# A change to a kernel

A Trainium2 kernel in Tile for eight cores. Each change is traced through the code before it is run; then its result is given, and at the end why.

## The inputs

From the reference program:

~~~python
D_MODEL = 1024
BATCH = 1
SEQ = 256
DEPTH = 2
HEAD_DIM = 64
D_MIX = D_MODEL
GROUP_W = D_MIX // 4
N_HEADS_A = GROUP_W // HEAD_DIM
N_HEADS_B = GROUP_W // HEAD_DIM
N_GROUPS_C = 4
N_GROUPS_D = 4
MOBA_BLOCK = 256
MOBA_TOPK = 3
QBLOCK = 128
ROPE_THETA = 500000.0
ROPE_DIM = HEAD_DIM // 4
SGU_CHUNK = 128
POOL_WINDOWS = (2, 4, 8, 16)
D_FF = 2816
CONV_WIDTH = 3
DN_ALPHA = (2 * DEPTH) ** 0.25
DN_BETA = (8 * DEPTH) ** -0.25
LN_EPS = 1e-5
IN_SIZES = (GROUP_W, GROUP_W, GROUP_W, GROUP_W, GROUP_W, GROUP_W, N_HEADS_B, GROUP_W, GROUP_W, GROUP_W)
IN_SPLITS = tuple(int(s) for s in np.cumsum(IN_SIZES)[:-1])
N_IN = int(sum(IN_SIZES))
kernel_name = "hybrid_moba_fox_sgu_pool_block"
_drawn_inputs = setup_float32
def setup_float32(seed: int = 0) -> dict:
    key = jax.random.key(0)
    ks = jax.random.split(key, 20)
    L = DEPTH
    nrm = jax.random.normal
    f32 = jnp.float32
    ch = GROUP_W // N_GROUPS_D
    return {
        'x': nrm(ks[0], (BATCH, SEQ, D_MODEL), f32),
        'w_in': nrm(ks[1], (L, D_MODEL, N_IN), f32) * D_MODEL ** -0.5,
        'b_forget': 3.0 + 0.1 * nrm(ks[2], (L, N_HEADS_B), f32),
        'sgu_ln_g': 1.0 + 0.05 * nrm(ks[3], (L, GROUP_W), f32),
        'sgu_ln_b': 0.02 * nrm(ks[4], (L, GROUP_W), f32),
        'sgu_w': nrm(ks[5], (L, N_GROUPS_C, SGU_CHUNK, SGU_CHUNK), f32) * SGU_CHUNK ** -0.5,
        'sgu_b': 1.0 + 0.1 * nrm(ks[6], (L, N_GROUPS_C, SGU_CHUNK), f32),
        'pool_w': nrm(ks[7], (L, N_GROUPS_D, ch, ch), f32) * ch ** -0.5,
        'pool_scale': 1.0 + 0.1 * nrm(ks[8], (L, GROUP_W), f32),
        'w_o': nrm(ks[9], (L, D_MIX, D_MODEL), f32) * D_MIX ** -0.5 * DN_BETA,
        'ln1_g': 1.0 + 0.05 * nrm(ks[10], (L, D_MODEL), f32),
        'ln1_b': 0.02 * nrm(ks[11], (L, D_MODEL), f32),
        'w_up': nrm(ks[12], (L, D_MODEL, 2 * D_FF), f32) * D_MODEL ** -0.5,
        'conv_w': nrm(ks[13], (L, CONV_WIDTH, 2 * D_FF), f32) * CONV_WIDTH ** -0.5,
        'conv_b': 0.02 * nrm(ks[14], (L, 2 * D_FF), f32),
        'w_down': nrm(ks[15], (L, D_FF, D_MODEL), f32) * D_FF ** -0.5 * DN_BETA,
        'ln2_g': 1.0 + 0.05 * nrm(ks[16], (L, D_MODEL), f32),
        'ln2_b': 0.02 * nrm(ks[17], (L, D_MODEL), f32),
    }
def setup_float32(seed=0):
    import zlib
    import numpy as np
    out = dict(_drawn_inputs(seed))
    spreads = {}
    factors = {'b_forget': 64.0,
     'sgu_ln_g': 8.0,
     'sgu_ln_b': 33.377,
     'sgu_b': 3.328,
     'pool_scale': 2.709,
     'conv_b': 6.606}
    for name, (base, spread) in spreads.items():
        noise = np.random.default_rng([zlib.crc32(name.encode()), seed]).standard_normal(out[name].shape)
        drawn = base * np.exp(spread * noise) if base else spread * noise
        out[name] = __import__('jax').numpy.asarray(drawn.astype(out[name].dtype))
    for name, factor in factors.items():
        out[name] = (out[name] * factor).astype(out[name].dtype)
    return out
def setup_inputs():
    return {k: jnp.asarray(v).astype(jnp.bfloat16) for k, v in setup_float32(0).items()}
~~~

## The kernel

This version passes the check below. Parts that the changes do not touch are left out, as marked.

~~~python
import numpy as np
import ml_dtypes
import concourse.bass as bass
from concourse import mybir
BF = mybir.dt.bfloat16
F32 = mybir.dt.float32
ACT = mybir.ActivationFunctionType
ALU = mybir.AluOpType
AX = mybir.AxisListType
CORES = ("core_a", "core_b", "hbm")
GROUPS = [list(range(8))]
ALPHA = float(4 ** 0.25)
# ... lines 13 to 18 stand in the diff
def input_shard_spec():
    return {
        "w_o": (None, None, CORES),
        "w_down": (None, None, CORES),
    }
def _constants():
# ... lines 25 to 30 left out
    pools, rows = [], []
# ... lines 32 to 35 left out
    for c in range(8):
# ... lines 37 to 39 left out
        pools.append(np.concatenate([band[:128], band[128:, 128:]], axis=1))
# ... lines 41 to 48 left out
        cs = np.concatenate([cc, ss], axis=1)
        cs = np.stack([cs * 0.125, cs], axis=1)
        cs = cs.reshape(2, 128, 64).transpose(1, 0, 2).reshape(128, 128)
        ex = np.tile(np.array([[flag, -0.5, 0.125, 1.0]], np.float32), (128, 1))
        rows.append(np.concatenate([cs, ex], axis=1))
    return shared, np.stack(pools).astype(bf), np.stack(rows).astype(np.float32)
def kernel(tc, ins, outs):
    nc = tc.nc
    out = outs[0]
    V, S, T, P = nc.vector, nc.scalar, nc.tensor, nc.gpsimd
    shared_np, pool_np, core_np = _constants()
    shared_d = nc.inline_tensor(shared_np, name="c_shared")
    pool_d = nc.inline_tensor(pool_np, name="c_pool")
    core_d = nc.inline_tensor(core_np, name="c_core")
    with (
# ... lines 64 to 67 left out
        tc.psum_pool(name="pbig", bufs=4) as pb,
        tc.psum_pool(name="ptr", bufs=2) as pt,
        tc.psum_pool(name="psm", bufs=1) as psm,
        tc.psum_pool(name="pdm", bufs=1) as pdm,
    ):
# ... lines 73 to 78 left out
        bufs = yT + z1 + z2 + aT[0] + aT[1] + sr
        with tc.manual_schedule(), tc.collective(replica_groups=GROUPS, shared_outs=[b[:] for b in bufs], sems=32) as cc:
            ld = nc.sync.dma_start
            la = nc.scalar.dma_start
            def after(dma, target, why="order"):
                tc.add_manual_dep(
                    dma.ins,
                    target.ins.name,
                    mybir.DependencyInfo(mybir.DependencyClass.Sync, mybir.DependencyReason.DATA),
                    reason=why,
                )
            apid = nc.scalar.partition_id()
# ... lines 91 to 93 left out
            ld(out=x_nat[:, 0], in_=ins["x"][0, 0:128])
            ld(out=idt[:], in_=shared_d[:, 0:128])
            ld(out=x_nat[:, 1], in_=ins["x"][0, 128:256])
            ident = idt[:]
            pid = nc.sync.partition_id()
# ... lines 99 to 105 stand in the diff
                    T.matmul(dm[:], lhsT=warm_t[:, 0:128], rhs=warm_t[:], start=True, stop=True)
            c32 = pid * 32
            grp = pid // 2
            qoff = pid * 64 + (pid // 4) * 512
            hb = pid % 4
            W = [wp.tile([128, 8, NW], BF, name=f"w_in{l}") for l in range(2)]
# ... lines 112 to 133 stand in the diff
                wo = ins["w_o"][l]
                return [
                    ld(out=w[0:64], in_=wo[0:512].rearrange("(r p) n -> p r n", p=64)),
                    ld(out=w[64:96], in_=wo[512:768].rearrange("(r p) n -> p r n", p=32)),
                    ld(out=w[96:128], in_=wo[768:1024].rearrange("(r p) n -> p r n", p=32)),
                ]
            def load_up(l):
                w = Wu[l]
                wu = ins["w_up"][l].rearrange("(r p) n -> p r n", p=128)
                return [
                    ld(out=w[:, q : q + 4, g * CH : (g + 1) * CH], in_=wu[:, q : q + 4, bass.ds(pid * CH + g * 2816, CH)])
                    for g in range(2)
                    for q in (0, 4)
                ]
            def load_down(l):
                w = Wd[l]
                wd = ins["w_down"][l].rearrange("(r c) n -> c r n", c=CH)
                return [ld(out=w[0:n, :, j], in_=wd[128 * j : 128 * j + n]) for j, n in enumerate(JW)]
# ... lines 152 to 159 stand in the diff
            flag = core[:, 128:129]
            mhalf = core[:, 129:130]
            qsc = core[:, 130:132]
            cr = cp.tile([8, 2, CH], BF, name="cr")
            vr = cp.tile([64, 128], BF, name="vr")
# ... lines 165 to 169 left out
            sh = cp.tile([128, 512], BF, name="sh")
            mask = sh[:, 0:128]
            U2 = sh[:, 128:384]
            upper = sh[:, 384:512]
# ... lines 174 to 179 left out
            agrp = apid // 2
            la(out=bsr[:], in_=ins["sgu_b"][:, bass.ds(agrp, 1)].rearrange("l g t -> g l t"))
            la(
                out=pw[:],
                in_=ins["pool_w"].rearrange("l g c d -> c l g d")[:, :, bass.ds(agrp, 1), bass.ds((apid % 2) * 32, 32)].rearrange("c l g d -> c l (g d)"),
            )
            la(out=psh[:], in_=ins["pool_scale"][:, bass.ds(apid * 32, 32)].rearrange("l c -> c l"))
            for k, o, n in (("conv_w", 0, 6), ("conv_b", 6, 2)):
                src = ins[k].rearrange("l t c -> (l t) c") if n == 6 else ins[k]
# ... lines 189 to 200 stand in the diff
                sem_i[0] += 1
                inc = cc.remote_dma_broadcast_einops(dst, src, remote_sem=s, repeat=pat)
                cc.wait_inc(s, inc, acquire=[dst])
            ones = cp.tile([128, 32], BF, name="ones")
            P.memset(ones[:], 1.0)
# ... lines 206 to 208 left out
            warm(11)
            xT = cp.tile([128, 8, 256], BF, name="xT")
            for i in range(2):
                p = pt.tile([128, 8, 128], BF, tag="tr", name="xtp")
# ... lines 213 to 215 left out
                warm(1)
            V.tensor_copy(out=bfb[:], in_=bfh[:])
            warm(4)
            xa = [cp.tile([128, 256], BF, name=f"xa{n}") for n in range(4)]
            VT = cp.tile([128, 64], BF, name="VT")
            own = cp.tile([128, 4, 2], F32, name="own")
            owna = cp.tile([128, 4, 2], F32, name="owna")
            CV = cp.tile([128, 3, 16], F32, name="CV")
# ... lines 224 to 230 stand in the diff
                V.tensor_tensor(out=wT[:], in0=sgt["p"][:], in1=upper.unsqueeze(1).to_broadcast([128, 2, 128]), op=ALU.mult)
            def prep_vt():
                sgt["v"] = pt.tile([128, 64], BF, tag="tr", name="vtp")
                T.transpose(sgt["v"][:], vr[:], ident[0:64, 0:64])
            def prep_conv():
                p = sgt["c"] = pb.tile([128, 512], F32, tag="big", name="cvp")[:, 0:24].bitcast(BF).rearrange("p (j n) -> p j n", j=3)
# ... lines 237 to 239 left out
            def prep():
                V.tensor_scalar(out=xa[0][:].unsqueeze(1), in0=xT[:, bass.ds(vpid, 1)], scalar1=ALPHA, scalar2=None, op0=ALU.mult)
                V.tensor_copy(out=own[:].unsqueeze(3), in_=VT[:].rearrange("p (n l r) -> p n l r", n=4, l=2)[:, :, :, bass.ds(vpid, 1)])
                mark = V.tensor_scalar(out=owna[:], in0=own[:], scalar1=ALPHA, scalar2=None, op0=ALU.mult)
                V.tensor_copy(out=CV[:, 0:2], in_=sgt["c"][:, 0:2])
                V.tensor_copy(out=CV[0:96, 2], in_=sgt["c"][0:96, 2])
# ... lines 246 to 251 left out
            def make_diag(l, js, e):
                res = []
                for j, g in sorted(PE_CONV):
                    for t in range(3):
# ... lines 256 to 259 left out
                        if e is S:
                            res.append(S.activation(out=d[0:n, 0:n], in_=ident[0:n, 0:n], func=ACT.Copy, scale=conv_p(j, g, l, t)))
                        else:
                            res.append(V.tensor_scalar(out=d[0:n, 0:n], in0=ident[0:n, 0:n], scalar1=conv_p(j, g, l, t), scalar2=None, op0=ALU.mult))
                        dg[l, j, g, t] = d
                return res
            fill = []
            def filler(n):
                for _ in range(n):
                    if fill:
                        fill.pop(0)()
                    else:
                        warm(1)
            def flush():
                while fill:
                    fill.pop(0)()
            def srow_part(o, w, a, n, base, l, late=False):
                gb = VT[:, base : base + 32].rearrange("p (t l r) -> p t l r", t=2, l=2)
                hold = {}
                def evac():
                    S.copy(out=o[:, a : a + n], in_=hold["p"][:])
                def step(r):
                    def go():
                        if r == 0:
                            hold["p"] = pb.tile([2, n], F32, tag="big", name="srp")
                        T.matmul(hold["p"][:], lhsT=gb[:, :, l, r], rhs=w[:, r, a : a + n], start=(r == 0), stop=(r == 7))
                        if r == 7 and not late:
                            evac()
                    return go
                fill.extend(step(r) for r in range(8))
                return evac
# ... lines 291 to 326 left out
                    stp = psm.tile([128, 2, 3], F32, tag="sm", name="stp")
# ... lines 328 to 336 left out
            def stats(n):
# ... lines 338 to 345 left out
                rs = kp.tile([128, 2], F32, name="rs")
                S.activation(out=rs[:], in_=lv[:], func=ACT.Exp, scale=-0.5)
                sb = kp.tile([128, 2, 6], BF, name="sb")
                S.activation(out=sb[:, :, 1], in_=lv[:], func=ACT.Exp, scale=0.5)
                V.tensor_copy(out=sb[:, :, 0], in_=red[:, :, 0])
                V.tensor_copy(out=sb[:, :, 2], in_=rs[:])
                V.tensor_tensor(out=sb[:, :, 4], in0=red[:, :, 0], in1=rs[:], op=ALU.mult)
                V.tensor_tensor(out=sb[:, :, 3], in0=rs[:], in1=sb[:, :, 2], op=ALU.subtract)
                return rs, sb
            def rows(sb, on_act):
                p = pt.tile([2, 256], F32, tag="tr", name="rowp")
                for i in range(2):
                    T.matmul(p[:, i * 128 : (i + 1) * 128], lhsT=sb[:, i, 0:2], rhs=ident, start=True, stop=True)
                o = kp.tile([2, 256], BF, name="rows")
                (S.copy if on_act else V.tensor_copy)(out=o[:], in_=p[:])
                return o
            def bcast_r(sb, on_act):
                p = psm.tile([128, 256], F32, tag="sm", name="bcp")
                for i in range(2):
                    h = slice(i * 128, (i + 1) * 128)
                    for q in range(2):
                        T.matmul(p[:, h], lhsT=sb[:, i, 2 + q : 3 + q].to_broadcast([128, 128]), rhs=ident, start=(q == 0), stop=(q == 1))
                rb = kp.tile([128, 256], F32, name="rb")
                (S.copy if on_act else V.tensor_copy)(out=rb[:], in_=p[:])
                return rb
            def bcast_m(sb):
                p = pt.tile([128, 256], F32, tag="tr", name="bcm")
                for i in range(2):
                    T.matmul(p[:, i * 128 : (i + 1) * 128], lhsT=sb[:, i, 4:5].to_broadcast([128, 128]), rhs=ident, start=True, stop=True)
                nb = kp.tile([128, 256], F32, name="nb")
                S.copy(out=nb[:], in_=p[:])
                return nb
            def residual(n, l, rb, nb, e=P):
                t = kp.tile([128, 256], F32, name="xt1")
                e.tensor_tensor(out=t[:], in0=zc[n][:], in1=rb[:], op=ALU.mult)
                t2 = kp.tile([128, 256], F32, name="xt2")
                e.tensor_tensor(out=t2[:], in0=t[:], in1=nb[:], op=ALU.add)
                gi = 0 if n % 2 == 0 else 2
                e.tensor_scalar(out=xa[n + 1][:], in0=t2[:], scalar1=owna[:, gi, l : l + 1], scalar2=owna[:, gi + 1, l : l + 1], op0=ALU.mult, op1=ALU.add)
            late = {}
            sIn = cp.tile([2, NW], BF, name="sIn")
            sU = [cp.tile([2, 2 * CH], BF, name=f"sU{l}") for l in range(2)]
# ... lines 388 to 395 stand in the diff
                f = kp.tile([128, 2], F32, name="f")
                vdb = kp.tile([128, 2, 128], BF, name="vdb")
                qkb = kp.tile([128, 2, 2, 64], BF, name="qkb")
                qkT = kp.tile([64, 2, 256], BF, name="qkT")
                bs = kp.tile([128, 2, 6], F32, name="bs")
# ... lines 401 to 411 left out
                def zmm(t, i, o, a, b, rr=range(8)):
                    for r in rr:
                        mm = T.matmul(t[i][:, o : o + b - a], lhsT=xin[:, r, half[i]], rhs=w[:, r, a:b], start=(r == 0), stop=(r == 7 and l == 0))
                    return mm
                def zcorr(t, i, o, a, b):
# ... lines 417 to 424 stand in the diff
                    V.scalar_tensor_tensor(out=lf[:], in0=f[:], scalar=0.0, in1=lg[:], op0=ALU.min, op1=ALU.subtract)
                    V.tensor_scalar(out=lh[:, 0], in0=lf[:], scalar1=flag, scalar2=None, op0=ALU.mult)
                    if p is not None:
                        qk_evac(0, p)
                    V.scalar_tensor_tensor(out=lh[:, 1], in0=lf[:], scalar=flag, in1=lh[:, 0], op0=ALU.mult, op1=ALU.subtract)
# ... lines 430 to 437 stand in the diff
                    for i in range(2):
                        V.bn_aggr(out=mv[:, i], in_=bs[:, i])
                    V.tensor_scalar(out=ve[:], in0=mv[:, :, 1], scalar1=EPS, scalar2=None, op0=ALU.add)
                    P.tensor_tensor(out=rv[:], in0=ve[:], in1=mhalf.to_broadcast([128, 2]), op=ALU.pow)
                def gate_norm2():
                    own_c = bass.ds((gpid % 2) * 32, 32)
                    for i in range(2):
                        P.tensor_scalar(out=vh[:, i], in0=gt[:, i, own_c], scalar1=mv[:, i, 0:1], scalar2=rv[:, i : i + 1], op0=ALU.subtract, op1=ALU.mult)
# ... lines 446 to 452 stand in the diff
                    V.tensor_tensor(out=t2[:, :, 0:8], in0=qk[:, :, 8:16], in1=cst[:, i, :, 16:24], op=ALU.mult)
                    V.tensor_tensor(out=t2[:, :, 8:16], in0=qk[:, :, 0:8], in1=cst[:, i, :, 24:32], op=ALU.mult)
                    V.tensor_tensor(out=qkb[:, i, :, 16:64], in0=qk[:, :, 16:64], in1=qk_s[i].unsqueeze(2).to_broadcast([128, 2, 48]), op=ALU.mult)
                    V.tensor_tensor(out=qkb[:, i, :, 0:16], in0=t1[:], in1=t2[:], op=ALU.add)
                def qk_trans(i):
                    qkp = pt.tile([64, 2, 128], BF, tag="tr", name="qkp")
                    for h in range(2):
                        T.transpose(qkp[:, h], qkb[:, i, h], ident)
                    return qkp
                def qk_evac(i, qkp, eng=V.tensor_copy):
                    eng(out=qkT[:, :, half[i]], in_=qkp[:])
                def vd(i):
                    src = za[i][:, NC : NC + 128]
                    if l:
                        V.tensor_scalar(out=vdb[:, i], in0=src, scalar1=r1[i], scalar2=None, op0=ALU.mult)
                    else:
                        S.copy(out=vdb[:, i], in_=src)
                cst, qk_s, r1 = cs, [qsc, qsc], [1.0, 1.0]
                uT = kp.tile([32, 256], BF, name="uT")
# ... lines 472 to 474 left out
                sm = kp.tile([128, 2], F32, name="sm")
                yd = kp.tile([32, 256], BF, name="yd")
                yc = kp.tile([32, 256], BF, name="yc")
                rc = kp.tile([128, 2], F32, name="rc")
                prT = kp.tile([128, 384], BF, name="prT")
                ya = kp.tile([64, 256], BF, name="ya")
                rng = ((0, 128), (128, 384))
                ps = {}
                def u_trans():
                    ps["u"] = psm.tile([32, 2, 128], BF, tag="sm", name="up_")
                    for i in range(2):
                        T.transpose(ps["u"][:, i], gt[:, i, 64:96], ident)
                def u_evac():
                    S.copy(out=uT[:], in_=ps["u"][:].rearrange("p a b -> p (a b)"))
                def score_tiles():
                    ps[1] = pb.tile([128, 512], F32, tag="big", name="S1")[:, 0:256]
                    ps[0] = pb.tile([128, 512], F32, tag="big", name="S0")[:, 0:128]
                def bias1():
                    S1 = ps[1]
                    T.matmul(S1, lhsT=lh[:, 0, 0:1].to_broadcast([128, 128]), rhs=U2, start=True, stop=False)
                    T.matmul(S1, lhsT=lh[:, 1, 0:1].to_broadcast([128, 128]), rhs=U2, start=False, stop=False)
                    T.matmul(S1[:, 128:256], lhsT=ident, rhs=mask, start=False, stop=False)
                    for n in range(2):
                        T.matmul(S1[:, 128:256], lhsT=lh[:, n, 1:2].to_broadcast([128, 128]), rhs=U2[:, 0:128], start=False, stop=False)
                def bias0():
                    S0 = ps[0]
                    T.matmul(S0, lhsT=ident, rhs=mask, start=True, stop=False)
                    for n in range(2):
                        T.matmul(S0, lhsT=lh[:, n, 0:1].to_broadcast([128, 128]), rhs=U2[:, 0:128], start=False, stop=False)
                def qk(i):
                    n = 128 * (i + 1)
                    T.matmul(ps[i], lhsT=qkT[:, 0, half[i]], rhs=qkT[:, 1, 0:n], start=False, stop=True)
                def rmax(i):
                    V.tensor_reduce(out=nm[:, i : i + 1], in_=ps[i], axis=AX.X, op=ALU.max, negate=True)
                def expo(i):
                    a, b = rng[i]
                    S.activation(out=pr[:, a:b], in_=ps[i], func=ACT.Exp, bias=nm[:, i : i + 1], scale=1.0, accum_out=sm[:, i : i + 1])
                def norm(i):
                    a, b = rng[i]
                    V.reciprocal(out=rc[:, i : i + 1], in_=sm[:, i : i + 1])
                    V.tensor_scalar(out=pr[:, a:b], in0=pr[:, a:b], scalar1=rc[:, i : i + 1], scalar2=None, op0=ALU.mult)
                def ptrans_t(i):
                    a, b = rng[i]
                    pp = ps["p", i] = pt.tile([128, 256], BF, tag="tr", name="pp")
                    for q in range(i + 1):
                        T.transpose(pp[:, 128 * q : 128 * q + 128], pr[:, a + 128 * q : a + 128 * q + 128], ident)
                def ptrans_v(i):
                    a, b = rng[i]
                    V.tensor_copy(out=prT[:, a:b], in_=ps["p", i][:, 0 : b - a])
                def attend(i):
                    a, b = rng[i]
# ... lines 526 to 540 stand in the diff
                def gate_mm():
                    mp = ps["m"] = psm.tile([32, 2, 128], F32, tag="sm", name="mp")
                    T.matmul(mp[:], lhsT=ones[0:1, 0:32], rhs=bsr[:, l].unsqueeze(1).to_broadcast([1, 2, 128]), start=True, stop=False)
# ... lines 544 to 624 stand in the diff
                    forget_b(qkp[0])
                    qk_evac(1, qkp[1])
                    score_tiles()
                    bias1()
                    bias0()
                    qk(1)
                    qk(0)
                    gate_bn(0)
                    gate_bn(1)
# ... lines 634 to 679 stand in the diff
                if l == 0:
                    prep()
                    after(load_in(1, (1, 2), nc.sync, pid)[0], make_diag(0, (0, 1), V)[2])
                    filler(8)
                    make_diag(0, (2,), S)
                zps = [pb.tile([128, 512], F32, tag="big", name="zo")[:, 0:128] for i in range(2)]
                def mm(i):
                    for r in range(8):
                        T.matmul(zps[i], lhsT=Wo[l][:, r], rhs=yT[l][:, r, half[i]], start=(r == 0), stop=False)
                    T.matmul(zps[i], lhsT=ident, rhs=xa[2 * l][:, half[i]], start=False, stop=True)
                post(zps, 2 * l, l, z1[l], mm, (1, 0), (5, 0))
                filler(1)
            def ffn(l):
                zin = z1[l]
                wu = Wu[l]
                hp = [pb.tile([128, 2, 256], F32, tag="big", name=f"hp{j}") for j in range(2)]
                hp2 = [pb.tile([128, 512], F32, tag="big", name=f"hp2{i}")[:, 0:256].rearrange("p (g t) -> p g t", g=2) for i in range(2)]
                ac = [kp.tile([128, 256], BF, name=f"ac{j}") for j in range(3)]
                hs = [[kp.tile([128, 256], BF, name=f"hs{g}") for g in range(2)] for j in range(3)]
                def up(j, g, r, h):
                    o = slice(g * CH + 128 * j, g * CH + 128 * j + JW[j])
# ... lines 701 to 704 left out
                def corr(j, i=None):
                    for g in range(2):
                        o = slice(g * CH + 128 * j, g * CH + 128 * j + JW[j])
                        if j == 2:
                            T.matmul(hp2[i][0 : JW[j], g], lhsT=sU[l][:, o], rhs=mrow[:, half[i]], start=False, stop=(g == 1))
                        else:
                            T.matmul(hp[j][0 : JW[j], g], lhsT=sU[l][:, o], rhs=mrow[:], start=False, stop=(g == 1))
                def scale(j, a, b):
                    n = JW[j]
                    for g in (1, 0):
                        src = hp2[a // 128][0:n, g] if j == 2 else hp[j][0:n, g, a:b]
                        V.tensor_tensor(out=hs[j][g][0:n, a:b], in0=src, in1=rb[0:n, a:b], op=ALU.mult)
                def conv(j, g, a, b):
                    n = JW[j]
                    t = hs[j][g]
                    if (j, g) in PE_CONV:
                        ps = (pt.tile([128, 256], F32, tag="tr", name="cvps") if a == 0 else pb.tile([128, 256], F32, tag="big", name="cvps"))
# ... lines 722 to 732 left out
                def act(j, cg, cv, a, b):
# ... lines 734 to 736 left out
                    if (j, 1) in PE_CONV:
                        res = V.scalar_tensor_tensor(out=ac[j][0:n, a:b], in0=cv[0:n, a:b], scalar=conv_bias(j, 1, l), in1=sg[0:n, a:b], op0=ALU.add, op1=ALU.mult)
                    else:
                        res = (P if j == 0 else V).tensor_tensor(out=ac[j][0:n, a:b], in0=cv[0:n, a:b], in1=sg[0:n, a:b], op=ALU.mult)
# ... lines 741 to 757 left out
                rs, sb = stats(2 * l)
                S.preload_act_table_set("silu_and_others")
                mrow = rows(sb, False)
# ... lines 761 to 798 left out
                        zd.extend(pb.tile([128, 512], F32, tag="big", name="zd")[:, 0:128] for _ in range(2))
# ... lines 800 to 836 left out
            cols = [slice(512 * c, 512 * c + 512) for c in range(2)]
            res = kp.tile([128, 2, 2, 512], BF, name="res")
# ... lines 839 to 842 left out
            rs = kp.tile([128, 2], F32, name="frs")
# ... lines 844 to 846 left out
                    U[i, c] = pb.tile([128, 512], F32, tag="big", name="fu")
# ... lines 848 to 879 left out
~~~

## The check

Each version is built for the chip and then run in the instruction-level simulator with its race detector on. The run must end, and the outputs must be finite and agree with the reference within bounds. A version can fail by a data race, a semaphore race, a deadlock, NaN or inf, wrong values, a read of memory that it has not written, or a refusal by the build. The simulator fills memory that was never written with NaN and refuses most reads of bytes that still belong to an earlier tile. Tile gives a tile its slot at its first write; tiles of one tag take their slots in the order in which the code first writes them, while other ready work may be reordered; a deadlock over slots is found when the kernel is built.

## Change 1, to the kernel above

~~~diff
--- before.py
+++ after.py
@@ -13,6 +13,8 @@
 EPS = 1e-5
 NEG = -1e30
 NW = 353
+NA = 224
+NC = 96
 CH = 352
 JW = (128, 128, 96)
 PE_CONV = {(0, 0), (1, 0), (2, 0), (2, 1)}
@@ -99,7 +101,7 @@
             warm_t = cp.tile([128, 256], BF, name="warm_t")
             V.memset(warm_t[:], 0.0)
             vpid = nc.vector.partition_id()
-            S.preload_act_table_set("gelu_and_others")
+            S.preload_act_table_set("natural_log_exp_and_others")
             dm = pdm.tile([128, 256], F32, tag="dm", name="dm")
             def warm(n):
                 for _ in range(n):
@@ -112,22 +114,21 @@
             Wo = [wp.tile([128, 8, 128], BF, name=f"w_o{l}") for l in range(2)]
             Wu = [wp.tile([128, 8, 2 * CH], BF, name=f"w_up{l}") for l in range(2)]
             Wd = [wp.tile([128, 8, 3, 128], BF, name=f"w_dn{l}") for l in range(2)]
-            def in_cols(p, l):
+            def in_cols(p):
                 q = p * 64 + (p // 4) * 512
-                o = 1 - l
                 return (
                     (0, 64, (p // 2) * 64 + 1796),
                     (64, 32, p * 32 + 1540),
-                    (224 * l + 96 * o, 1, p % 4 + 1536),
+                    (224, 1, p % 4 + 1536),
                     (225, 64, q),
                     (289, 64, q + 256),
-                    (96 + o, 64, q + 512),
-                    (160 + o, 64, (p // 2) * 64 + 2052),
+                    (96, 64, q + 512),
+                    (160, 64, (p // 2) * 64 + 2052),
                 )
             def load_in(l, ks, eng, p):
                 w = W[l]
                 wi = ins["w_in"][l].rearrange("(r p) n -> p r n", p=128)
-                cols = in_cols(p, l)
+                cols = in_cols(p)
                 return [eng.dma_start(out=w[:, :, cols[k][0] : cols[k][0] + cols[k][1]], in_=wi[:, :, bass.ds(cols[k][2], cols[k][1])]) for k in ks]
             def load_o(l):
                 w = Wo[l]
@@ -152,8 +153,8 @@
             bfh = cp.tile([128, 2, 1], BF, name="bfh")
             bfb = cp.tile([128, 2, 1], F32, name="bfb")
             P.dma_start(out=bfh[:], in_=ins["b_forget"][:, bass.ds(gpid % 4, 1)].partition_broadcast(128))
-            load_in(0, (0, 1, 2), nc.scalar, apid)
-            load_in(0, (3, 4), nc.sync, pid)
+            load_in(0, (2, 3, 0, 1), nc.scalar, apid)
+            load_in(0, (4,), nc.sync, pid)
             core = cp.tile([128, 132], F32, name="core")
             ld(out=core[:], in_=core_d[bass.ds(pid, 1)].rearrange("a p n -> p (a n)"))
             cs = core[:, 0:128].rearrange("p (i h n) -> p i h n", i=2, h=2)
@@ -189,12 +190,12 @@
                 P.dma_start(out=cr[o : o + n], in_=src.rearrange("a (g c) -> a g c", g=2)[:, :, bass.ds(gpid * CH, CH)])
             for n, k in enumerate(("sgu_ln_g", "sgu_ln_b")):
                 P.dma_start(out=lngb[:, n], in_=ins[k][:, bass.ds(gpid * 32, 32)].partition_broadcast(128))
+            ld(out=sh[:], in_=shared_d[:, 128:640])
             load_in(0, (5, 6), nc.sync, pid)
-            ld(out=sh[:], in_=shared_d[:, 128:640])
             ld(out=sgw[:], in_=ins["sgu_w"].rearrange("l g t s -> t l g s")[:, :, bass.ds(grp, 1)].rearrange("t l g s -> t l (g s)"))
             ld(out=pm[:], in_=pool_d[bass.ds(pid, 1)].rearrange("a p n -> p (a n)"))
-            load_up(0)
             load_o(0)
+            up0 = load_up(0)
             sem_i = [0]
             def gather(dst, src, pat="R p f -> S p R f"):
                 s = cc.sems[sem_i[0]]
@@ -224,7 +225,7 @@
             wT = cp.tile([128, 2, 128], BF, name="wT")
             sgt = {}
             def prep_sgu():
-                sgt["p"] = psm.tile([128, 2, 128], BF, tag="sm", name="wtp")
+                sgt["p"] = pt.tile([128, 2, 128], BF, tag="tr", name="wtp")
                 for l in range(2):
                     T.transpose(sgt["p"][:, l], sgw[:, l], ident)
             def prep_sgu_v():
@@ -388,8 +389,6 @@
             half = [slice(0, 128), slice(128, 256)]
             def mixer(l, xin):
                 w = W[l]
-                NC = 97 - l
-                NA = 225 - l
                 zb = [pb.tile([128, 512], F32, tag="big", name=f"zb{i}") for i in range(2)]
                 za = [pb.tile([128, 512], F32, tag="big", name=f"za{i}") for i in range(2)]
                 gt = kp.tile([128, 2, 96], BF, name="gt")
@@ -417,8 +416,6 @@
                     T.matmul(t[i][:, o : o + b - a], lhsT=mrow[:, half[i]], rhs=sIn[:, a:b], start=False, stop=True)
                 def forget_a():
                     V.scalar_tensor_tensor(out=af[:], in0=f[:], scalar=-1.0, in1=f[:], op0=ALU.mult, op1=ALU.max)
-                    if l == 0:
-                        S.preload_act_table_set("natural_log_exp_and_others")
                     S.activation(out=ef[:], in_=af[:], func=ACT.Exp, scale=-1.0)
                     S.activation(out=lg[:], in_=ef[:], func=ACT.Ln, bias=1.0)
                 def forget_b(p=None):
@@ -430,8 +427,6 @@
                 def gelu():
                     for i in range(2):
                         S.activation(out=gt[:, i], in_=za[i][:, 0:96], func=ACT.Gelu, scale=r1[i])
-                    for i in range(2 * (1 - l)):
-                        S.activation(out=f[:, i : i + 1], in_=za[i][:, 96:97], func=ACT.Identity, scale=r1[i], bias=bfb[:, l])
                 def gate_bn(i):
                     V.bn_stats(out=bs[:, i], in_=gt[:, i, 0:64])
                 def gate_ag():
@@ -446,7 +441,7 @@
                     P.tensor_tensor(out=vg[:], in0=vh[:], in1=lngb[:, 0, l].unsqueeze(1).to_broadcast([128, 2, 32]), op=ALU.mult)
                     P.tensor_tensor(out=vn[:], in0=vg[:], in1=lngb[:, 1, l].unsqueeze(1).to_broadcast([128, 2, 32]), op=ALU.add)
                 def rope(i):
-                    qk = zb[i][:, l : l + 128].rearrange("p (h d) -> p h d", h=2)
+                    qk = zb[i][:, 1:129].rearrange("p (h d) -> p h d", h=2)
                     t1 = kp.tile([128, 2, 16], F32, name="t1")
                     t2 = kp.tile([128, 2, 16], F32, name="t2")
                     V.tensor_tensor(out=t1[:], in0=qk[:, :, 0:16], in1=cst[:, i, :, 0:16], op=ALU.mult)
@@ -526,15 +521,16 @@
                     op = pt.tile([64, 128], F32, tag="tr", name="op")
                     for q in range(i + 1):
                         T.matmul(op[:], lhsT=vdb[:, q, 0:64], rhs=prT[:, a + 128 * q : a + 128 * q + 128], start=(q == 0), stop=(q == i))
-                    V.tensor_copy(out=ya[:, half[i]], in_=op[:])
+                    res = V.tensor_copy(out=ya[:, half[i]], in_=op[:])
                     gather(yT[l][0:64, :, half[i]], ya[:, half[i]])
+                    return res
                 def pool_mm():
                     ps["d"] = pb.tile([128, 512], F32, tag="big", name="dp_")[0:64, 0:256]
                     T.matmul(ps["d"], lhsT=vdb[:, 0, 64:128], rhs=pm[:, 0:256], start=True, stop=False)
                     T.matmul(ps["d"][:, 128:256], lhsT=vdb[:, 1, 64:128], rhs=pm[:, 256:384], start=False, stop=True)
                     S.copy(out=pdT[:], in_=ps["d"])
                 def pool_out():
-                    dq = pb.tile([128, 512], F32, tag="big", name="dq")[0:32, 0:256] if l else pt.tile([32, 256], F32, tag="tr", name="dq")[:]
+                    dq = pb.tile([128, 512], F32, tag="big", name="dq")[0:32, 0:256]
                     T.matmul(dq, lhsT=pw[:, l], rhs=pdT[:], start=True, stop=True)
                     S.activation(out=yd[:], in_=dq, func=ACT.Copy, scale=psc[:, l : l + 1])
                     gather(yT[l][96:128], yd[:])
@@ -544,81 +540,22 @@
                     for q in range(2):
                         T.matmul(mp[:, q], lhsT=vn[:, q], rhs=wT[:, l], start=False, stop=(q == 1))
                 def gate_out():
-                    V.tensor_tensor(out=yc[:], in0=ps["m"][:].rearrange("p a b -> p (a b)"), in1=uT[:], op=ALU.mult)
+                    res = V.tensor_tensor(out=yc[:], in0=ps["m"][:].rearrange("p a b -> p (a b)"), in1=uT[:], op=ALU.mult)
                     gather(yT[l][64:96], yc[:])
+                    return res
                 qkp = []
-                if l == 0:
-                    mms = [zmm(za, i, 0, 0, NC) for i in range(2)]
-                else:
-                    mms = [zmm(zb, 0, 0, NA, NW)]
-                    filler(1)
-                    zmm(zb, 1, 0, NA, NW)
-                    flush()
-                if l == 0:
-                    gelu()
-                    warm(3)
-                    u_trans()
-                    warm(5)
-                    gate_bn(0)
-                    gate_bn(1)
-                    gate_ag()
-                    gate_norm2()
-                    forget_a()
-                    u_evac()
-                    for i in range(2):
-                        zmm(zb, i, 0, NA, NW)
-                    rope(0)
-                    forget_b()
-                    prep_vt()
-                    qkp = [qk_trans(0)]
-                    qk_evac(0, qkp[0], S.copy)
-                    S.copy(out=VT[:], in_=sgt["v"][:])
-                    rope(1)
-                    zmm(za, 0, NC, NC, NA)
-                    vd(0)
-                    qkp.append(qk_trans(1))
-                    qk_evac(1, qkp[1])
-                    score_tiles()
-                    prep_sgu()
-                    prep_sgu_v()
-                    bias1()
-                    bias0()
-                    qk(1)
-                    qk(0)
-                    gate_mm()
-                    zmm(za, 1, NC, NC, NA)
-                    srow_part(sU[0], Wu[0], 0, CH, 0, 0)
-                    srow_part(sU[0], Wu[0], CH, CH, 0, 0)
-                else:
-                    after(load_up(1)[0], mms[0])
-                    load_o(1)
-                    rs, sb = stats(1)
-                    late["sIn"]()
-                    mrow = rows(sb, False)
-                    rb1 = bcast_r(sb, True)
-                    nb1 = bcast_m(sb)
-                    residual(1, 0, rb1, nb1)
-                    zmm(za, 0, 0, 0, NA, range(2))
-                    for i in range(2):
-                        zcorr(zb, i, 0, NA, NW)
-                    zmm(za, 0, 0, 0, NA, range(2, 8))
-                    rqk = kp.tile([128, 2, 2], F32, name="rqk")
-                    V.tensor_tensor(out=rqk[:], in0=rs[:].unsqueeze(2).to_broadcast([128, 2, 2]), in1=qsc.unsqueeze(1).to_broadcast([128, 2, 2]), op=ALU.mult)
-                    csr = kp.tile([128, 2, 2, 32], F32, name="csr")
-                    V.tensor_tensor(out=csr[:], in0=cs, in1=rs[:].unsqueeze(2).unsqueeze(3).to_broadcast([128, 2, 2, 32]), op=ALU.mult)
-                    cst, qk_s = csr[:], [rqk[:, 0], rqk[:, 1]]
-                    r1 = [rs[:, i : i + 1] for i in range(2)]
-                    zmm(za, 1, 0, 0, NA, range(6))
-                    for i in range(2):
-                        V.tensor_scalar(out=f[:, i : i + 1], in0=zb[i][:, 0:1], scalar1=r1[i], scalar2=bfb[:, l], op0=ALU.mult, op1=ALU.add)
+                def forget():
+                    for i in range(2):
+                        if l:
+                            V.tensor_scalar(out=f[:, i : i + 1], in0=zb[i][:, 0:1], scalar1=r1[i], scalar2=bfb[:, l], op0=ALU.mult, op1=ALU.add)
+                        else:
+                            V.tensor_scalar(out=f[:, i : i + 1], in0=zb[i][:, 0:1], scalar1=bfb[:, l], scalar2=None, op0=ALU.add)
                     forget_a()
                     S.preload_act_table_set("gelu_and_others")
                     rope(0)
                     rope(1)
                     qkp.append(qk_trans(0))
-                    zmm(za, 1, 0, 0, NA, range(6, 8))
-                    for i in range(2):
-                        zcorr(za, i, 0, 0, NA)
+                def scores():
                     gelu()
                     S.preload_act_table_set("natural_log_exp_and_others")
                     qkp.append(qk_trans(1))
@@ -634,46 +571,78 @@
                     gate_ag()
                     gate_norm2()
                     u_trans()
+                if l == 0:
+                    zmm(zb, 0, 0, NA, NW)
+                    zmm(zb, 1, 0, NA, NW)
+                    forget()
+                    for i in range(2):
+                        zmm(za, i, 0, 0, NC)
+                    scores()
+                    for i in range(2):
+                        zmm(za, i, NC, NC, NA)
+                    prep_vt()
+                    prep_sgu()
+                    srow_part(sU[0], Wu[0], 0, CH, 0, 0)
+                    srow_part(sU[0], Wu[0], CH, CH, 0, 0)
+                else:
+                    mms = [zmm(zb, 0, 0, NA, NW)]
+                    filler(1)
+                    zmm(zb, 1, 0, NA, NW)
+                    flush()
+                    after(load_up(1)[0], mms[0])
+                    load_o(1)
+                    rs, sb = stats(1)
+                    late["sIn"]()
+                    mrow = rows(sb, False)
+                    rb1 = bcast_r(sb, True)
+                    nb1 = bcast_m(sb)
+                    residual(1, 0, rb1, nb1)
+                    zmm(za, 0, 0, 0, NA, range(2))
+                    for i in range(2):
+                        zcorr(zb, i, 0, NA, NW)
+                    zmm(za, 0, 0, 0, NA, range(2, 8))
+                    rqk = kp.tile([128, 2, 2], F32, name="rqk")
+                    V.tensor_tensor(out=rqk[:], in0=rs[:].unsqueeze(2).to_broadcast([128, 2, 2]), in1=qsc.unsqueeze(1).to_broadcast([128, 2, 2]), op=ALU.mult)
+                    csr = kp.tile([128, 2, 2, 32], F32, name="csr")
+                    V.tensor_tensor(out=csr[:], in0=cs, in1=rs[:].unsqueeze(2).unsqueeze(3).to_broadcast([128, 2, 2, 32]), op=ALU.mult)
+                    cst, qk_s = csr[:], [rqk[:, 0], rqk[:, 1]]
+                    r1 = [rs[:, i : i + 1] for i in range(2)]
+                    zmm(za, 1, 0, 0, NA, range(6))
+                    forget()
+                    zmm(za, 1, 0, 0, NA, range(6, 8))
+                    for i in range(2):
+                        zcorr(za, i, 0, 0, NA)
+                    scores()
                     srow_part(sU[1], Wu[1], 0, CH, 0, 1)
                     srow_part(sU[1], Wu[1], CH, CH, 0, 1)
                 rmax(1)
                 rmax(0)
-                if l == 0:
-                    gate_out()
                 expo(1)
                 expo(0)
+                vd(0)
+                vd(1)
                 if l == 0:
-                    vd(1)
-                    norm(1)
-                    norm(0)
-                    filler(2)
+                    S.copy(out=VT[:], in_=sgt["v"][:])
+                    prep_sgu_v()
                     V.tensor_copy(out=psc[:], in_=psh[:])
-                else:
-                    vd(0)
-                    vd(1)
-                    warm(5)
-                    pool_mm()
-                    u_evac()
-                    norm(1)
-                    norm(0)
-                    warm(2)
+                warm(5)
+                pool_mm()
+                u_evac()
+                norm(1)
+                norm(0)
+                warm(2)
                 ptrans_t(1)
-                if l:
-                    pool_out()
+                pool_out()
                 ptrans_t(0)
-                if l:
-                    filler(1)
+                filler(1)
                 ptrans_v(1)
                 ptrans_v(0)
+                attend(1)
+                last = attend(0)
+                gate_mm()
+                gt_op = gate_out()
                 if l == 0:
-                    pool_mm()
-                attend(1)
-                attend(0)
-                if l:
-                    gate_mm()
-                    gate_out()
-                if l == 0:
-                    pool_out()
+                    after(up0[2], last)
                     prep_conv()
                 else:
                     filler(9)
~~~

### Trace

Step 1. The hunks in order.
- `NA = 224`, `NC = 96` become module constants.
- The first ACT table preload changes.
- `in_cols` loses `l`; layer 0 now packs `W[0]` as layer 1 packed `W[1]`.
- The first loads of `W[0]` are split differently over the scalar and sync queues.
- `sh` loads before parts (5, 6); `load_o(0)` precedes `load_up(0)`, which is kept as `up0`.
- `wtp` moves from tag "sm" to "tr".
- The layer-0 forget activation and preload go; `rope` reads columns 1:129 in both layers.
- `attend` and `gate_out` return their V instruction; layer-0 `dq` moves from "tr" to "big".
- The mixer body becomes `forget()`, `scores()` and a shared tail, with `after(up0[2], last)` added.

Step 2. Does `W[0]` have every column written, in the place its readers expect? The entries cover 0:64, 64:96, 224, 225:289, 289:353, 96:160 and 160:224, 353 columns without a gap. Parts 2, 3, 0, 1 go by scalar, 4, then 5 and 6 by sync, so all seven are loaded. `zmm(zb, i, 0, NA, NW)` gives 129 columns: 0 is the forget logit, 1:65 q, 65:129 k. `forget` reads `zb[i][:, 0:1]` and `rope` reads 1:129. `za` 0:96 is gate and u, 96:160 is v, 160:224 the pool input, and `vd` takes `NC : NC + 128`. For layer 1 the old formulas with l = 1 gave 224, 96, 160, 224 and 96, so nothing shifts there. The packing agrees.

Step 3. Is the new layer-0 forget instruction legal? `V.tensor_scalar(... in0=zb[i][:, 0:1], scalar1=bfb[:, l], scalar2=None, op0=ALU.add)` has one PSUM input, a [128, 1] fp32 scalar and an SBUF output. `bfb` is written by `V.tensor_copy(out=bfb[:], in_=bfh[:])` before the mixer. The arithmetic is still z + b. In layer 1, `cst`, `qk_s` and `r1` are reassigned in `mixer` before `forget()` runs, and the nested functions read them at the call. In layer 0 they hold `cs`, `[qsc, qsc]` and 1.0.

Step 4. Are the ACT tables right at each use? Layer 0: natural_log_exp preloaded, `forget_a` does Exp and Ln, then gelu is preloaded, `gelu()` runs, and natural_log_exp comes back before `expo`. The Trainium skill's ScalarE page puts exp and ln in that set. Layer 1 keeps its order. The removed `if l == 0` preload is covered by the initial one.

Step 5. Tag "big", four slots, layer 0. First writes: zb0, zb1, za0, za1 fill slots 0 to 3. S1 takes slot 0 after `forget` and `rope(0)` read zb0; S0 takes slot 1 after zb1's readers. Could a reader of zb wait behind S1? `forget` and both `rope` calls precede `score_tiles()` and need nothing from scores. `d` and `dq` take slots freed by `expo(1)`, `expo(0)`, `vd(0)` or `vd(1)`; all are written earlier on S. `filler(1)` opens the first srp in another of these slots. `cvp` takes another of them. `filler(8)` runs srp steps 1 to 7 with the copy, then the second srp's step 0, in a slot free after `S.copy(out=pdT[:]...)`. The two zo tiles take slots free after the `yd` activation, the first srp's copy or the last read of `cvp`. `cvp` was freed by the copies in `prep()`. No reader stands behind the tile that needs its slot. The body of `post` is left out.

Step 6. Tag "tr", two slots: after the two `xtp`, layer 0 writes qkp0, qkp1, vtp, wtp, pp1, pp0, op1, op0. vtp waits for `qk_evac(0, p)` in `forget_b`, wtp for `qk_evac(1, qkp[1])`; both come earlier on V. pp1 waits for `S.copy(out=VT[:]...)`, pp0 for `prep_sgu_v()`; both are written before `ptrans_t(1)`. op1 follows `ptrans_v(1)`. Tag "sm" holds `up_`, then `mp` after `u_evac()`, then `stp` after `gate_out`. These queues turn over.

Step 7. Does `zmm(za, i, NC, NC, NA)`, with `start=(r == 0)`, harm columns 0:96? The Trainium skill's PSUM page says `first_mm` clears the bank's bits and keeps the data. The first group is finished at r = 7, and `gelu()` is traced before the second group. Those are S reads and PE writes of one bank, which Tile's bank dependency serializes. No matmul adds to 0:96 afterwards. Clean.

Step 8. The moved producers. `wT`, `psc` and `VT` are written in the layer-0 tail before `gate_mm`, `pool_out` and the first `filler`. `vn` comes from `gate_norm2` in `scores()`, and `uT` from `u_evac()` before `gate_out`. `mask` and `U2` are in `sh`, loaded ahead of the mixer. `vdb` has both halves before `pool_mm`. `sgt["v"]` and `sgt["p"]` are set by `prep_vt()` and `prep_sgu()` first. `sgt["c"]` still precedes `prep()`.

Step 9. The added wait: `after(up0[2], last)`. `up0` is ordered (g0, q0), (g0, q4), (g1, q0), (g1, q4). So the third DMA waits for the copy into `ya[:, half[0]]`, and the fourth stands behind it on sync. Does `last` need either? Before `attend(0)` only `filler(1)` touches `Wu[0]`: step 0 reads row 0, columns 0:352, flat elements 0 to 351 per partition, written by `up0[0]`. `up0[2]` begins at element 352, so even interval tracking finds no overlap. Steps 1 to 7 and g = 1 come in `filler(8)`, after `last`. `idt`, `sh`, `sgw`, `pm` and `Wo[0]` are issued on sync before `up0`. No printed cycle.

Step 10. Could a gather close that cycle? The engine that issues `cc.remote_dma_broadcast_einops` is not printed, so suppose it is sync. The gathers of `yd` and `ya[:, half[1]]` would then stand behind `up0[2]`. `last` writes `half[0]`, other columns than the attend(1) gather reads, and neither `yd` nor `yT` feeds it. `wait_inc` acquires only `dst`, whose printed reader is `mm(i)`, later. The engine that carries that wait is unseen, and this is the residual doubt. The edge points at an instruction traced later, as does the existing `after(load_in(1, ...)[0], make_diag(...)[2])`; that builder form works, while the absence of a cycle rests on step 9.

Step 11. Do semaphore uses still pair? Layer 0 takes its four `yT` indices in the order pool, attend(1), attend(0), gate on every core, since the program is common. The count of gathers into `yT` is still four per mixer, and each gather has its own semaphore.

Step 12. Values: attention, pool and gate formulas are unchanged, and `dq` keeps its [32, 256] shape in a 2 KiB tile. `gt_op` is unused in the lines printed.

Step 13. No fault was found. The riskiest new access is the sync wait of `up0[2]` on `last`; `srow_part`'s step 0, reading only `w[:, 0, 0:352]` from `up0[0]`, closes it. The forecast is a pass, with a small chance of a deadlock through the unseen gather or `post` lines.

Verdict before the run: it passes the check (chance of passing: 84 in 100).

### Result

The version passed the check.

## Why change 1 passed

A near version deadlocked:

~~~text
concourse.bass_interp.DeadlockException: Deadlock detected!
Tile S1_363 (needed by I-365, InstMatmult from kernel.py::489) is waiting for a slot of tag 'big' of pool 'pbig' (bufs=4); all of that tag's slots are held by za0_268, za1_269, zb0_266, zb1_267.
If the tiles on a line above must be live at the same time, raise bufs= for their tag or give some of them another tag.
Core 0, ins I-208, InstDMACopy from kernel.py::145 deadlocked waiting for instruction I-564, InstTensorCopy from kernel.py::524 to complete in instruction I-208
Core 0, ins I-209, InstDMACopy from kernel.py::145 deadlocked waiting for instruction I-208, InstDMACopy from kernel.py::145 to start in instruction I-209
[cut]
~~~

From that version to this one:

~~~diff
--- before.py
+++ after.py
@@ -590,40 +590,4 @@
                     zmm(zb, 1, 0, NA, NW)
                     flush()
-                if l == 0:
-                    gelu()
-                    warm(3)
-                    u_trans()
-                    warm(5)
-                    gate_bn(0)
-                    gate_bn(1)
-                    gate_ag()
-                    gate_norm2()
-                    forget_a()
-                    u_evac()
-                    for i in range(2):
-                        zmm(zb, i, 0, NA, NW)
-                    rope(0)
-                    forget_b()
-                    prep_vt()
-                    qkp = [qk_trans(0)]
-                    qk_evac(0, qkp[0], S.copy)
-                    S.copy(out=VT[:], in_=sgt["v"][:])
-                    rope(1)
-                    zmm(za, 0, NC, NC, NA)
-                    vd(0)
-                    qkp.append(qk_trans(1))
-                    qk_evac(1, qkp[1])
-                    score_tiles()
-                    prep_sgu()
-                    prep_sgu_v()
-                    bias1()
-                    bias0()
-                    qk(1)
-                    qk(0)
-                    gate_mm()
-                    zmm(za, 1, NC, NC, NA)
-                    srow_part(sU[0], Wu[0], 0, CH, 0, 0)
-                    srow_part(sU[0], Wu[0], CH, CH, 0, 0)
-                else:
                     after(load_up(1)[0], mms[0])
                     load_o(1)
~~~

The easiest place to break was tag "big", whose pool has `bufs=4`. In layer 0, zb0, zb1, za0 and za1 take all four slots before `score_tiles()` asks for S1. A slot is freed only when every access to its tile is done, so no matmul ahead of which S1 stands may still need the tile whose slot S1 wants.

This version keeps that. `forget()`, with both `rope` calls, is traced before `scores()` and holds the last layer-0 reads of zb0 and zb1. After S1's first write, the remaining accesses to za0 and za1 are the second `zmm(za, i, NC, NC, NA)`, and `vd`; they hold two slots that S1 and S0, which follow zb0 and zb1, do not need.

The near version kept the old `if l == 0:` block after the new one. Layer 0 then ran `zmm(zb, i, 0, NA, NW)` and `rope` again behind the first `bias1()`. zb0 could not be released until matmuls queued after S1's first one. The message names this: S1_363, needed by matmul I-365, waits while za0_268, za1_269, zb0_266 and zb1_267 hold every slot. I-208 waiting for I-564, likely `after(up0[2], last)`, and I-209 behind it, only follow. The deciding rule comes from the code and the message. Deleting the old block removes the late accesses.

On a chip. No chip run of this version is shown, and a pass in the simulator leaves that open.

The trace in hindsight. Step 5 decided it: it asked whether any zb reader waits behind S1 and closed that with `forget` and `rope` preceding `score_tiles()`. The near run confirms that this was the live risk.

Step 9 is false in "Steps 1 to 7 and g = 1 come in `filler(8)`": after `filler(1)`, 15 of 16 steps remain, so `filler(8)` runs seven of the first part and only step 0 of the second. Seven g = 1 steps stay queued, which leaves the conclusion intact because they come later still.

Step 13 ranked the `up0[2]` wait above the slots; the near message shows that wait only as a consequence. Steps 5 and 10 left `post` and the gathers' issuing engine open; the pass settles that neither makes a cycle here in the simulator. Step 10 is false in "The engine that carries that wait is unseen": `cc.wait_inc(s, inc, acquire=[dst])`, with no `block_collective`, executes nothing and holds no engine. This core's later reads and writes of `dst` wait for the count, so that doubt was empty.

To carry over. When a mixer's instruction order is rewritten around a PSUM tag whose slots are all held, list every access to each holder, old blocks left in place included, and check that none is queued behind the first write of the tile that needs its slot.
